# A change to a kernel

A Trainium2 kernel in raw Bass. Each change is traced through the code before it is run; then its result is given, and at the end why.

## The inputs

From the reference program:

~~~python
D_MODEL = 2048
BATCH = 1
SEQ = 256
DEPTH = 1
DEC_BATCH = 8
DEC_SEQ = 1
PAST_LEN = 2048
PAGE_SIZE = 128
A_HEADS = 4
A_DK = 128
A_DV = 128
A_WIDTH = A_HEADS * A_DV
B_HEADS = 8
B_DK = 128
B_DV = 128
B_WIDTH = B_HEADS * B_DV
C_BLOCKS = 8
C_WIDTH = 512
C_BLOCK = C_WIDTH // C_BLOCKS
RG_C = 8.0
CONV_W = 4
MIX_WIDTH = A_WIDTH + B_WIDTH + C_WIDTH
D_FF = -(-8 * D_MODEL // (3 * 256)) * 256
CHUNK = 64
NORM_EPS = 1e-6
L2_EPS = 1e-6
IN_SIZES = (A_HEADS * A_DK, A_HEADS * A_DK, A_WIDTH, A_WIDTH,
            B_HEADS * B_DK, B_HEADS * B_DK, B_WIDTH, B_WIDTH,
            B_HEADS, B_HEADS,
            C_WIDTH, C_WIDTH)
IN_TOTAL = sum(IN_SIZES)
kernel_name = "hybrid_hgrn2_gdn_rglru_decode_step"
~~~

The reference program's inputs, by name, type and shape:

~~~text
x_prompt: float32 [1, 256, 2048]
x_sample: float32 [8, 1, 2048]
state_hgrn: float32 [1, 8, 4, 128, 128]
state_gdn: float32 [1, 8, 8, 128, 128]
state_gdn_conv: float32 [1, 8, 3, 3072]
state_rglru_h: float32 [1, 8, 512]
state_rglru_conv: float32 [1, 8, 3, 512]
ln_mix_pre: float32 [1, 2048]
ln_mix_post: float32 [1, 2048]
ln_ffn_pre: float32 [1, 2048]
ln_ffn_post: float32 [1, 2048]
w_in: float32 [1, 2048, 7184]
w_out: float32 [1, 2048, 2048]
a_lb_logits: float32 [1, 512]
a_norm: float32 [1, 128]
b_conv_w: float32 [1, 4, 3072]
b_A_log: float32 [1, 8]
b_dt_bias: float32 [1, 8]
b_norm: float32 [1, 128]
c_conv_w: float32 [1, 4, 512]
c_conv_b: float32 [1, 512]
c_wa: float32 [1, 8, 64, 64]
c_ba: float32 [1, 512]
c_wx: float32 [1, 8, 64, 64]
c_bx: float32 [1, 512]
c_lam: float32 [1, 512]
w_gate: float32 [1, 2048, 5632]
w_up: float32 [1, 2048, 5632]
w_down: float32 [1, 5632, 2048]
~~~

## The kernel

This version passes the check below. Parts that the changes do not touch are left out, as marked.

~~~python
from contextlib import ExitStack
from math import log
import concourse.bass as bass
from concourse import mybir
F32 = mybir.dt.float32
F32R = mybir.dt.float32r
ALU = mybir.AluOpType
ACT = mybir.ActivationFunctionType
AX = mybir.AxisListType
ds = bass.ds
P = 128
L = 256
NB = 8
T = L + NB
# ... lines 15 to 26 left out
LEVELS = 7
CONVW = 4
XW = 3 + L + NB * CONVW
# ... lines 30 to 48 left out
def hybrid_layer(nc, x_prompt, x_sample, state_hgrn, state_gdn, state_gdn_conv, state_rglru_h, state_rglru_conv,
# ... lines 50 to 54 left out
    with ExitStack() as ctx:
        at = [16640]
        place = {}
        def put(name, shape, dt=F32, offset=None):
            size = 4
            for s in shape[1:]:
                size *= s
            if offset is None:
                offset = at[0]
                at[0] += -(-size // 32) * 32
            assert offset + size <= 229368, (name, offset + size)
            place[name] = offset
            return nc.alloc_sbuf_tensor_at(name, [*shape], dt, offset=offset)
# ... lines 68 to 75 left out
        masks = put("masks", [P, 1 + LEVELS, P])
# ... lines 77 to 81 left out
        ident = masks[:, 0, :]
        eps = consts[:, 0:1]
        overlay = at[0]
# ... lines 85 to 92 left out
        hist_b = put("hist_b", [P, NB, 3, 24])
        gates = put("gates", [P, 6, 4, 4])
        sgates = put("sgates", [P, 2, 4, 16])
        lamc = put("lamc", [P, 2, 4])
# ... lines 97 to 102 stand in the diff
        nrm = put("nrm", [P, 2, 2, T])
        oT = put("oT", [P, 2, T])
        nwT = put("nwT", [P, 2, P])
        decay = put("decay", [P, 4, P])
        eb = put("eb", [P, 4, P])
        kb = put("kb", [P, 4, P])
# ... lines 109 to 112 left out
        QK = put("QK", [P, 4, P])
        TT = put("TT", [P, 4, P])
        u = put("u", [P, 4, P])
        Ss = put("Ss", [P, 16, P])
# ... lines 117 to 120 left out
        TM = rsv[:, 512:1024].rearrange("p (x t) -> p x t", x=4)
        lev = put("lev", [P, LEVELS, 512], offset=place["decay"])
        prod = sqv[:, 0:1024].rearrange("p (l t) -> p l t", l=8)
        attT = TT
        qA = u[:, :, :].rearrange("p (j c) t -> p j (c t)", j=2)
        q_s = small[:, 2, :]
        v_s = small[:, 4, :]
        bA = sqv[:, 0:512].rearrange("p (x t) -> p x t", x=4)
# ... lines 129 to 134 stand in the diff
        wbd = put("wbd", [P, 2, 4, P])
        xtok = [put("xtok0", [P, D], offset=place["kb"]), put("xtok1", [P, D], offset=place["sq"]),
                put("xtok2", [P, D], offset=place["AT"])]
        xn = put("xn", [P, 3, D], offset=place["cat_hi"])
        hF = put("hF", [P, KT, T], offset=place["cat_hi"])
        stage = put("stage", [P, 8, P], offset=place["nrm"])
        bab = put("bab", [16, T], offset=place["decay"])
        gw = put("gw", [P, KT, 16], offset=place["cat_hi"] + 12 * D)
        gw_hi = put("gw_hi", [P, KT, 16], F32R, offset=place["cat_hi"] + 12 * D + 1024)
        gw_lo = put("gw_lo", [P, KT, 16], F32R, offset=place["cat_hi"] + 12 * D + 2048)
        xss = put("xss", [P, 2, 3], offset=place["decay"] + 3840)
        gt = put("gt", [P, 3, 16], offset=place["decay"] + 2048)
        zz = put("zz", [P, 6, 28], offset=place["decay"] + 2304)
        sel = put("sel", [8, 2, 8, 8], offset=place["decay"] + 3072)
        bcA = put("bcA", [P, 8], offset=place["decay"] + 3648)
        bcD = put("bcD", [P, 8], offset=place["decay"] + 3680)
        gb = put("gb", [P, 2, 16], offset=place["decay"] + 3712)
        mixg = put("mixg", [P, KT, T], offset=place["decay"])
        rows = put("rows", [P, 4, P], offset=place["sq"])
        hid_hi = put("hid_hi", [P, FT, T], F32R, offset=overlay)
        hid_lo = put("hid_lo", [P, FT, T], F32R, offset=overlay + FT * T * 4)
        after = overlay + 2 * FT * T * 4
        sqo = put("sqo", [P, 2, 2, T], offset=after)
        sacc = put("sacc", [P, 2, T], offset=after + 32 * T)
        sgate = put("sgate", [P, 2, T], offset=after + 16 * T)
        hidF = put("hidF", [P, 2, T], offset=after + 24 * T)
        ffg = put("ffg", [P, KT, T], offset=place["act_lo"])
        ytok = put("ytok", [P, 3, D], offset=overlay)
        ps = ctx.enter_context(nc.psum_tensor("ps", [P, 8, 512], F32))
        def acc(par):
            return ps[:, 2 * par:2 * par + 2, 0:T]
        def quad(bank):
            return ps[:, bank, :].rearrange("p (x t) -> p x t", x=4)
# ... lines 168 to 192 left out
        mx = {n: sem("mx_" + n) for n in (
# ... lines 194 to 202 left out
            "kb",
# ... lines 204 to 209 left out
            "at",
# ... lines 211 to 224 left out
            "oc",
            "ks",
            "qkp",
# ... lines 228 to 233 stand in the diff
            "osq",
            "oss",
            "oln",
# ... lines 237 to 243 left out
        a_ = {n: sem("ha_" + n) for n in (
# ... lines 245 to 257 left out
            "at",
# ... lines 259 to 282 left out
        def _(sp):
# ... lines 284 to 288 left out
            def load(c, slot, src, first=False):
                if not first:
                    sp.wait_ge(lo_done, c - RING + 1)
                sp.dma_start(raw[:, slot], src).then_inc(raw_in[slot], 16)
# ... lines 293 to 317 left out
            sp.dma_start(bcA[:, :], b_A_log.broadcast_to([P, 8])).then_inc(bc_in, 16)
            sp.dma_start(bcD[:, :], b_dt_bias.broadcast_to([P, 8])).then_inc(bc_in, 16)
# ... lines 320 to 347 left out
            for q in range(4):
                cols = slice(512 * q, 512 * q + 512)
                for t, n in enumerate((P, P, NB)):
                    dst = y_prompt[0, t * P:(t + 1) * P, cols] if t < 2 else y_sample[:, 0, cols]
# ... lines 352 to 355 left out
                    sp.dma_start(dst, ytok[0:n, t, cols]).then_inc(y_out, 16)
            sp.wait_ge(y_out, 16 * 12)
        @block.gpsimd
        def _(pool):
# ... lines 360 to 388 left out
            def history(n, slot, tile0, is_c=False):
                if not isinstance(n, int) or n > 0:
                    pool.wait_ge(conv_done, n)
                hv = params[:, C_HIST:C_HIST + 96].rearrange("p (b j k) -> p b j k", j=3, k=4) if is_c else hist_b
                wv = params[:, C_CONV:C_CONV + 16].rearrange("p (j k) -> p j k", k=4) if is_c else \
                    params[:, B_CONV:B_CONV + 96].rearrange("p (j k) -> p j k", k=24)
                for t in range(2):
                    dst = xraw[:, slot, t, 3 + L:XW].rearrange("p (b j) -> p b j", j=CONVW)
                    src = hv[:, :, :, ds(tile0 + t, 1)].rearrange("p b j o -> p b (j o)")
                    pool.tensor_copy(dst[:, :, 0:3], src).then_inc(hist_in, 1)
# ... lines 399 to 402 left out
            def states(n, k, src):
                if not isinstance(n, int) or n > 0:
                    pool.wait_ge(mx["st"], 64 * n)
                settled()
                for j in range(2):
# ... lines 408 to 414 stand in the diff
                    pool.dma_start(dst_s[0, :, ds(2 * k + j, 1)].rearrange("b o d e -> d (b o) e"),
                                   Ss[:, 8 * j:8 * j + 8, :]).then_inc(mx["st"], 16)
                    pool.dma_start(dst_p[0, 0, ds(2 * k + j, 1)].rearrange("o d e -> d (o e)"),
                                   S[:, j, 1, :]).then_inc(mx["st"], 16)
            def b_mixer(n, between=None):
                states(n, n, state_gdn)
                pool.wait_ge(mx["dec"], n + 1)
                pool.tensor_tensor(decay[:, :, :], decay[:, :, :],
                                   upper[:, :].unsqueeze(1).broadcast_to([P, 4, P]), ALU.mult).then_inc(mx["cau"], 1)
                pool.wait_ge(mx["at"], 2 * n + 2)
                for l in range(2, LEVELS + 1):
# ... lines 426 to 431 left out
                    pool.tensor_tensor(AL, AT[:, :, :], masks[:, l, :].unsqueeze(1).broadcast_to([P, 4, P]),
# ... lines 433 to 440 left out
            for w, src in enumerate((c_wa, c_wx)):
                for h in range(2):
                    pool.dma_start(wbd[64 * h:64 * h + 64, w, :, 64 * h:64 * h + 64],
                                   src[0, h:8:2].rearrange("n i j -> i n j")).then_inc(wbd_in, 16)
# ... lines 445 to 465 left out
            for b in range(NB):
                src = rows[24 * b:24 * b + 24, 1] if b < 5 else rows[24 * (b - 5):24 * (b - 5) + 24, 2]
                pool.dma_start(o_gconv_s[0, b, 2].rearrange("(k p) -> k p", p=P), src).then_inc(tl_out, 16)
# ... lines 469 to 478 left out
        def _(pe):
# ... lines 480 to 499 left out
            pe.transpose(ps[:, 6, 0:112], stage[0:112, 0], ident[0:112, 0:112]).then_inc(par0_pe, 1)
# ... lines 501 to 522 left out
            def turn_x(q):
# ... lines 524 to 527 left out
                for k in range(4):
                    last = pe.transpose(ps[:, TURN_BANKS[q % 3], k * P:k * P + n],
                                        xtok[t][0:n, (k0 + k) * P:(k0 + k) * P + P], ident[0:n, 0:n])
# ... lines 531 to 545 left out
            def turn_gates():
                pe.wait_ge(st_dve, 7)
                for t in range(3):
                    n = P if t < 2 else NB
                    last = pe.transpose(ps[0:n, 6, 16 * t:16 * t + 16], bab[0:16, t * P:t * P + n], ident[0:16, 0:16])
                last.then_inc(st_pe, 1)
            def gating():
                pe.wait_ge(st_dve, 31)
                g2 = gt[:, 0:2, 8:16]
# ... lines 555 to 560 stand in the diff
                    if not isinstance(n, int) or n > 0:
                        pe.wait_ge(mx["ors"], n)
                    for i in range(4):
                        last = pe.matmul(ps[:, 4 + i, 0:T], ones[:, :], sq[:, i], start=True, stop=True)
                    last.then_inc(mx["ss"], 1)
                if hp == 3:
                    pe.wait_ge(mx["ln"], n + 1)
                    pe.wait_ge(mx["pair"], 2 * n + 2)
                    for x in range(4):
                        pe.matmul(ps[:, 4, x * P:x * P + P], pair[:, F_G, x:x + 1].broadcast_to([P, P]), upper[:, :],
                                  start=True, stop=True)
                    for x in range(4):
                        pe.matmul(ps[:, 5, x * P:x * P + P], pair[:, F_BETA, x:x + 1].broadcast_to([P, P]), ident,
                                  start=True, stop=True)
                    for x in range(4):
                        last = pe.transpose(ps[:, 7, x * P:x * P + P],
                                            qkv[:, 2, x // 2, (x % 2) * P:(x % 2) * P + P], ident)
                    last.then_inc(mx["bc"], 1)
                if hp == 5:
                    pe.wait_ge(mx["nrm"], 2 * n + 2)
                    for x in range(4):
                        last = pe.transpose(ps[:, 6, x * P:x * P + P],
                                            nrm[:, 1, x // 2, (x % 2) * P:(x % 2) * P + P], ident)
                    last.then_inc(mx["tr"], 1)
                if 7 <= hp <= 10:
# ... lines 586 to 588 left out
                    for x in range(4 * hp - 28, 4 * hp - 24):
                        last = pe.matmul(ps[:, 7, 2 * x:2 * x + 2], Ss[:, x, :],
                                         nrm[:, :, x // 8, L + x % 8], start=True, stop=True)
                    if hp == 10:
                        last.then_inc(mx["ks"], 1)
                if hp == 6:
                    pe.wait_ge(mx["kb"], n + 1)
                    pe.wait_ge(mx["eb"], n + 1)
                    pe.wait_ge(mx["d"], 2 * n + 2)
                    for x in range(4):
                        kn = nrm[:, 1, x // 2, (x % 2) * P:(x % 2) * P + P]
                        pe.matmul(ps[:, 4, x * P:x * P + P], kn, kb[:, x, :], start=True, stop=True)
# ... lines 601 to 606 stand in the diff
                if 12 <= hp <= 23:
                    l = 2 + (hp - 12) // 2
                    if hp % 2 == 0:
                        pe.wait_ge(mx["al"], 6 * n + l - 1)
                        pe.wait_ge(mx["t"], 12 * n + 2 * l - 3)
                        for x in range(4):
                            last = pe.matmul(ps[:, 4, x * P:x * P + P], AL[:, x, :], TM[:, x, :], start=True, stop=True)
                        last.then_inc(mx["x"], 1)
                    else:
                        pe.wait_ge(mx["xc"], 6 * n + l - 1)
                        for x in range(4):
                            last = pe.matmul(ps[:, 5, x * P:x * P + P], XM[:, x, :], TT[:, x, :], start=True, stop=True)
                        if l == LEVELS - 1:
                            for x in range(4):
                                last = pe.matmul(ps[:, 6, x * P:x * P + P], TT[:, x, :], XM[:, x, :],
# ... lines 622 to 636 stand in the diff
                        pe.matmul(ps[:, 4, j * P:j * P + P], TT[:, 2 * j, :], vb[:, 2 * j, :], start=True, stop=True)
                    for j in range(2):
                        last = pe.matmul(ps[:, 5, j * P:j * P + P], kbe[:, 2 * j + 1, :], TT[:, 2 * j + 1, :],
# ... lines 640 to 647 left out
                if hp == 26:
                    pe.wait_ge(mx["s1c"], n + 1)
                    for j in range(2):
                        o = ps[:, 4, 256 + j * P:256 + j * P + P]
                        pe.matmul(o, TT[:, 2 * j + 1, :], vb[:, 2 * j + 1, :], start=True, stop=False)
                        last = pe.matmul(o, nwT[:, j, :], S[:, j, 0, :], start=False, stop=True)
                    last.then_inc(mx["u1"], 1)
                if hp == 27:
# ... lines 656 to 659 left out
                    for x in range(4):
                        o = ps[:, 6, x * P:x * P + P]
                        last = pe.matmul(o, u[:, x, :], QK[:, x, :], start=True, stop=(x % 2 == 0))
# ... lines 663 to 673 left out
            def a_step(hp, n, k):
                if hp == 8:
                    pe.wait_ge(a_["wp"], 2 * k + 1)
                    pe.wait_ge(mx["ors"], n)
                    for x in range(4):
                        pe.transpose(ps[:, 6, x * P:x * P + P], kend_f[:, x, :], ident)
                    for x in range(4):
# ... lines 681 to 705 stand in the diff
                    pe.matmul(ps[:, b0, 0:P], nrm[:, 0, x // 2, t], qA[:, x // 2, t], start=True, stop=True)
                    for l in range(1, LEVELS + 1):
                        w = lev[:, l - 1, x * P:x * P + P]
                        last = pe.matmul(ps[:, b0 + l // 4, (l % 4) * P:(l % 4) * P + P], w, w, start=True, stop=True)
                    last.then_inc(a_["at"], 1)
                if 24 <= hp <= 26:
                    if hp == 24:
                        pe.wait_ge(a_["pr"], 8 * k + 8)
                    for x in range((0, 6, 11)[hp - 24], (6, 11, 16)[hp - 24]):
                        last = pe.matmul(ps[:, 7, x:x + 1], Ss[:, x, :], q_s[:, x:x + 1], start=True, stop=True)
# ... lines 716 to 803 left out
            pe.transpose(ps[0:80, 6, 3 * P:4 * P], tc[:, 0:80], ident).then_inc(tl_pe, 1)
# ... lines 805 to 870 left out
        def _(act):
            def A(out, in_, f=ACT.Copy, **kw):
                return act.activation(out, in_, f, **kw)
# ... lines 874 to 931 left out
            def evac_conv(g, par, n, slot, tail, tile0):
                acc_ready(g)
                act.wait_ge(hist_in, 4 * n + 4)
                A(xraw[:, slot, :, 3:3 + L], acc(par)[:, :, 0:L]).then_inc(raw_q, 1)
                new = xraw[:, slot, :, 3 + L:XW].rearrange("p t (b j) -> p t b j", j=CONVW)[:, :, :, 3]
                A(new, acc(par)[:, :, L:T]).then_inc(raw_q, 1)
                A(tail[:, 0:11, ds(tile0, 2)], acc(par)[:, :, L - 3:T].rearrange("p t k -> p k t"))\
                    .then_inc(drained[par], 1)
            def silu_conv(n, which, f=ACT.Silu):
                act.wait_ge(conv_done, n + 1)
                A(qkv[:, which, :, 0:L], conv[:, :, 0:L], f).then_inc(silu_done, 1)
                A(qkv[:, which, :, L:T], conv[:, :, L + 3:CW:CONVW], f).then_inc(silu_done, 1)
# ... lines 944 to 949 stand in the diff
                last.then_inc(mx["sdec"], 1)
            def b_step(pos, n):
                first = isinstance(n, int) and n == 0
# ... lines 953 to 965 left out
                if pos == 2:
                    act.wait_ge(mx["d"], 2 * n + 1)
                    A(eb[:, :, :], quad(4), ACT.Exp).then_inc(mx["eb"], 1)
                if pos == 3:
                    act.wait_ge(mx["d"], 2 * n + 2)
                    A(decay[:, :, :], decay[:, :, :], ACT.Exp).then_inc(mx["dec"], 1)
                if 6 <= pos <= 11:
# ... lines 973 to 978 stand in the diff
                        act.wait_ge(mx["pair"], 2 * n + 2)
                    decay_states(n, pos - 6, spair[:, 0, :])
                if pos == 12:
                    act.wait_ge(mx["u0"], n + 1)
                    A(u[:, 0:4:2, :], quad(4)[:, 0:2]).then_inc(mx["u0c"], 1)
                    A(nwT[:, :, :], quad(5)[:, 0:2], scale=-1.0).then_inc(mx["u0c"], 1)
                    act.wait_ge(mx["s1"], n + 1)
                    A(S[:, :, 0, :], quad(6)[:, 0:2]).then_inc(mx["s1c"], 1)
                if pos == 13:
                    act.wait_ge(mx["u1"], n + 1)
                    A(u[:, 1:4:2, :], quad(4)[:, 2:4]).then_inc(mx["u1c"], 1)
                finish(pos, n)
            def finish(pos, n):
                if pos == 13:
                    act.wait_ge(mx["so"], n + 1)
                    A(oT[:, :, 0:L], ps[:, 6, :].rearrange("p (j t) -> p j t", j=2)).then_inc(mx["oc"], 1)
# ... lines 995 to 1004 left out
            def a_step(pos, n, k):
                if pos == 0:
# ... lines 1007 to 1009 left out
                    A(nrm[:, 1], qkv[:, 1], ACT.Abs).then_inc(a_["ln"], 1)
                    act.wait_ge(a_["ln"], 3 * k + 1)
                    A(nrm[:, 1], nrm[:, 1], ACT.Exp, scale=-1.0).then_inc(a_["ln"], 1)
                    act.wait_ge(a_["ln"], 3 * k + 2)
                    A(nrm[:, 1], nrm[:, 1], ACT.Ln, bias=1.0).then_inc(a_["ln"], 1)
                if pos == 1:
                    act.wait_ge(a_["lf"], 2 * k + 1)
                    A(small[:, 0, :].rearrange("p (j b) -> p j b", j=2), nrm[:, 1, :, L:T], ACT.Exp).then_inc(a_["fs"], 1)
                    act.wait_ge(a_["lf"], 2 * k + 2)
                    A(nrm[:, 0], nrm[:, 0], ACT.Exp).then_inc(a_["k"], 1)
                if pos in (3, 5):
                    h = slice(0, 4) if pos == 3 else slice(4, 7)
                    act.wait_ge(a_["d"], 14 * k + (8 if pos == 3 else 14))
                    A(lev[:, h], lev[:, h], ACT.Exp).then_inc(a_["e"], 1)
                if pos == 2:
                    act.wait_ge(a_["b"], 4 * k + 4)
                    for x in range(4):
                        A(kend_f[:, x, :], bA[:, x, :], ACT.Exp, scale=-1.0, bias=bA[:, x, P - 1:P]).then_inc(a_["ex"], 1)
                    A(nwT[:, :, :], bA[:, 1:4:2, :], ACT.Exp).then_inc(a_["ex"], 1)
                    A(small[:, 1, 0:4], bA[:, :, P - 1], ACT.Exp).then_inc(a_["ex"], 1)
                if pos == 4:
# ... lines 1031 to 1036 stand in the diff
                        act.wait_ge(a_["fs"], k + 1)
                    decay_states(n, pos - 4, small[:, 0, :])
                if pos == 12:
                    act.wait_ge(mx["s1"], n + 1)
                    A(S[:, :, 0, :], quad(4)[:, 0:2]).then_inc(mx["s1c"], 1)
                finish(pos, n)
            def round_(r, kind, prev, mixer):
                for pos in range(SLOTS):
# ... lines 1045 to 1059 left out
                    if kind == "b" and pos in (6, 10, 14):
                        if not isinstance(r, int) or r > 0:
                            act.wait_ge(mx["nrm"], 2 * r)
                            if pos == 14:
                                act.wait_ge(mx["us"], 6 * r)
# ... lines 1065 to 1080 left out
            def free_qkv(r, q):
                n = r - 1
                if n < B_ROUNDS:
                    act.wait_ge(mx["nrm"], 2 * n + 2)
                    if q == 2:
                        act.wait_ge(mx["us"], 6 * n + 6)
# ... lines 1087 to 1121 left out
            def rg_step(pos):
# ... lines 1123 to 1125 left out
                if pos == 1:
# ... lines 1127 to 1132 left out
                    for t in range(4):
                        A(ca[:, t], nrm[:, t // 2, t % 2], ACT.Exp, scale=lamc[:, 0, t:t + 1]).then_inc(c_["a"], 1)
                    for t in range(4):
                        A(cth[:, t], nrm[:, t // 2, t % 2], ACT.Tanh, scale=lamc[:, 1, t:t + 1]).then_inc(c_["a"], 1)
# ... lines 1137 to 1156 left out
            def out_norm(n, bank):
                act.wait_ge(o_pe, n + 1)
                A(rbc[:, :], ps[:, bank, 0:T], ACT.Ln, scale=1.0 / D, bias=eps).then_inc(o_r, 1)
# ... lines 1160 to 1220 left out
        def _(dve):
            mul, add, sub = ALU.mult, ALU.add, ALU.subtract
            tt, stt, tsc = dve.tensor_tensor, dve.scalar_tensor_tensor, dve.tensor_scalar
            def lo(c, slot):
                dve.wait_ge(hi_done, c + 1)
                tt(w_lo[:, slot], raw[:, slot], w_hi[:, slot].bitcast(F32), sub).then_inc(lo_done, 1)
            for i, (t, n) in enumerate(((2, NB), (0, P), (1, P))):
# ... lines 1228 to 1233 left out
            for q in range(4):
                if q < AHEAD:
                    lo(q, q)
                for k in range(4 * q, 4 * q + 4):
                    dve.wait_ge(xn_hi, k + 1)
                    stt(act_lo[:, k], ps[:, 2 + k % 4, 0:T], params[:, G_MIX_PRE + k:G_MIX_PRE + k + 1],
                        act_hi[:, k].bitcast(F32), mul, sub).then_inc(xn_lo, 1)
            dve.wait_ge(gw_s, 1)
            tt(gw_lo[:, :, :], gw[:, :, :], gw_hi[:, :, :].bitcast(F32), sub).then_inc(gw_s, 1)
            def parameters():
                dve.wait_ge(st_pe, 1)
                dve.tensor_copy(params[:, 112:PCOLS], ps[:, 6, 112:PCOLS]).then_inc(st_dve, 1)
                hv = hist_b[:, :, :, :].rearrange("p b j k -> p (b j k)")
                dve.tensor_copy(hv[:, 0:512], ps[:, 7, :]).then_inc(st_dve, 1)
                dve.tensor_copy(hv[:, 512:576], ps[:, 4, 0:64]).then_inc(st_dve, 1)
# ... lines 1249 to 1254 stand in the diff
                dve.wait_ge(raw_pe, q + 1)
                dve.tensor_copy(xT[:, k0:k0 + 4, t * P:t * P + n], quad(TURN_BANKS[q % 3])[:, :, 0:n])\
                    .then_inc(raw_cp, 1)
            def gating():
# ... lines 1259 to 1265 left out
                tt(z, gt[:, :, 8:16], bcD[:, :].unsqueeze(1).broadcast_to([P, 3, 8]), add)
# ... lines 1267 to 1273 left out
                link(tsc(zz[:, 2, :], zz[:, 1, :], 2.0, None, add))
# ... lines 1275 to 1297 left out
            def gating_table():
                dve.wait_ge(st_act, 11)
                gbv = gb[:, :, :].rearrange("p a (c k j) -> p a c k j", c=2, k=4)
                for c in range(2):
                    gv = gates[:, :, :, c:4:2]
                    dve.tensor_copy(gv[:, F_B], gbv[:, 0, c])
                    tt(gv[:, F_KEND], gbv[:, 1, c], gbv[:, 0, c], sub).then_inc(st_dve, 1)
# ... lines 1305 to 1332 left out
            def b_step(pos, n):
# ... lines 1334 to 1340 left out
                if pos == 1:
                    dve.wait_ge(mx["rs"], n + 1)
                    rv = rs[:, :, :].rearrange("p (a j) t -> p a j t", a=2)
                    stt(nrm[:, 0], qkv[:, 0], float(P) ** -0.5, rv[:, 0], mul, mul).then_inc(mx["nrm"], 1)
                    tt(nrm[:, 1], qkv[:, 1], rv[:, 1], mul).then_inc(mx["nrm"], 1)
                if pos == 2:
                    dve.wait_ge(mx["bc"], n + 1)
                    dve.wait_ge(mx["pair"], 2 * n + 2)
                    dve.wait_ge(mx["nrm"], 2 * n + 2)
                    tt(decay[:, :, :], quad(4), up4(F_B), sub).then_inc(mx["d"], 1)
                    dve.wait_ge(mx["d"], 2 * n + 1)
                    tsc(decay[:, :, :], decay[:, :, :], 0.0, None, ALU.min).then_inc(mx["d"], 1)
                    kn = nrm[:, 1, :, 0:L]
                    tt(kb[:, :, :].rearrange("p (j c) t -> p j (c t)", j=2), kn,
                       ps[:, 5, :].rearrange("p (j t) -> p j t", j=2), mul).then_inc(mx["kb"], 1)
                    tt(vb[:, :, :], quad(7), up4(F_BETA), mul).then_inc(mx["tm"], 1)
                    dve.wait_ge(mx["tr"], n + 1)
                    tt(k_end[:, :, :], quad(6), up4(F_KEND), mul).then_inc(mx["tm"], 1)
                    tt(kbe[:, :, :], quad(6), up4(F_BETAEXP), mul).then_inc(mx["tm"], 1)
                if pos == 3:
                    dve.wait_ge(mx["eb"], n + 1)
                    tt(eb[:, :, :].rearrange("p (j c) t -> p j (c t)", j=2), nrm[:, 0, :, 0:L],
                       eb[:, :, :].rearrange("p (j c) t -> p j (c t)", j=2), mul).then_inc(mx["qe"], 1)
                    tt(small[:, 0, :].rearrange("p (j b) -> p j b", j=2), nrm[:, 0, :, L:T], nrm[:, 1, :, L:T], mul)\
                        .then_inc(mx["qkp"], 1)
                if pos == 4:
                    dve.wait_ge(mx["g"], n + 1)
                    dve.wait_ge(mx["cau"], n + 1)
                    tt(AT[:, :, :], quad(4), decay[:, :, :], mul).then_inc(mx["at"], 1)
                    dve.wait_ge(mx["at"], 2 * n + 1)
                    m1 = masks[:, 1, :].unsqueeze(1).broadcast_to([P, 4, P])
                    tt(AL, AT[:, :, :], m1, mul).then_inc(mx["qe"], 1)
                    dve.wait_ge(mx["qe"], 2 * n + 2)
                    tt(TT[:, :, :], ident.unsqueeze(1).broadcast_to([P, 4, P]), AL, sub).then_inc(mx["tt"], 1)
# ... lines 1375 to 1380 stand in the diff
                    if l == LEVELS - 1:
                        tt(TM, TM, quad(6), sub).then_inc(mx["t"], 1)
                    tt(TT[:, :, :], TT[:, :, :], quad(5), sub).then_inc(mx["t"], 1)
                    if l < LEVELS - 1:
                        dve.wait_ge(mx["t"], 12 * n + 2 * l - 2)
                        dve.transpose(TM, TT[:, :, :]).then_inc(mx["t"], 1)
                if pos == 6:
                    dve.wait_ge(mx["ks"], n + 1)
                    dve.wait_ge(mx["qk"], n + 1)
                    kq = ps[:, 7, 0:32].rearrange("p (x two) -> p x two", two=2)
                    n5 = 6 * n
                    tt(small[:, 2, :], kq[:, :, 1], spair[:, 0, :], mul).then_inc(mx["us"], 1)
                    tt(small[:, 4, :], kq[:, :, 0], spair[:, 0, :], mul).then_inc(mx["us"], 1)
                    dve.tensor_copy(small[:, 5, :], ps[:, 7, 32:48]).then_inc(mx["us"], 1)
                    dve.wait_ge(mx["us"], n5 + 1)
                    v_s = qkv[:, 2, :, L:T]
                    j2 = lambda a: a.rearrange("p (j b) -> p j b", j=2)
                    tt(j2(small[:, 2, :]), v_s, j2(small[:, 2, :]), sub).then_inc(mx["us"], 1)
# ... lines 1399 to 1409 stand in the diff
                    after(mx["st"], 64 * n)
# ... lines 1411 to 1422 stand in the diff
                dve.wait_ge(mx["og"], 2 * n + 1)
                tt(oT[:, :, :], oT[:, :, :], qkv[:, 3], mul).then_inc(mx["og"], 1)
                dve.wait_ge(mx["og"], 2 * n + 2)
                dve.tensor_copy(cat_hi[:, ds(tile0, 2)], oT[:, :, :]).then_inc(mx["ohi"], 1)
                dve.wait_ge(mx["ohi"], n + 1)
                tt(cat_lo[:, ds(tile0, 2)], oT[:, :, :], cat_hi[:, ds(tile0, 2)].bitcast(F32), sub)\
                    .then_inc(mx["olo"], 1)
            def a_step(pos, n, k):
                if pos == 0:
                    dve.wait_ge(mx["so"], n)
                    dve.wait_ge(a_["ln"], 3 * k + 3)
                    dve.tensor_copy(qA, qkv[:, 0, :, 0:L]).then_inc(a_["q"], 1)
                    dve.tensor_copy(q_s.rearrange("p (j b) -> p j b", j=2), qkv[:, 0, :, L:T]).then_inc(a_["q"], 1)
                    dve.tensor_copy(v_s.rearrange("p (j b) -> p j b", j=2), qkv[:, 2, :, L:T]).then_inc(a_["q"], 1)
                    stt(nrm[:, 1], qkv[:, 1], 0.0, nrm[:, 1], ALU.min, sub).then_inc(a_["lf"], 1)
                    dve.wait_ge(a_["lf"], 2 * k + 1)
                    tt(nrm[:, 0], nrm[:, 1], qkv[:, 1], sub).then_inc(a_["lf"], 1)
# ... lines 1440 to 1445 stand in the diff
                    two = lambda a: a.rearrange("p (j c) t -> p j (c t)", j=2)
                    tt(two(kend_f), two(kend_f), nrm[:, 0, :, 0:L], mul).then_inc(a_["wp"], 1)
                    dve.wait_ge(a_["q"], 3 * k + 3)
                    tt(nwT[:, :, :], nwT[:, :, :], qA[:, :, P:L], mul).then_inc(a_["wp"], 1)
                if pos in (1, 2, 3):
                    dve.wait_ge(a_["b"], 4 * k + 4)
                    for l in ((0, 1, 2), (3, 4), (5, 6))[pos - 1]:
                        m = 1 << l
                        v = lambda a: a.rearrange("p (n h m) -> p n h m", h=2, m=m)
                        bv = v(sqv[:, 0:512])
                        mid = bv[:, :, 0, m - 1:m].broadcast_to([P, 256 // m, m])
# ... lines 1457 to 1463 stand in the diff
                    dve.wait_ge(a_["q"], 3 * k + 3)
                    for l in ((0,), (1, 2), (3, 4), (5, 6))[pos - 4]:
                        m = 1 << l
                        h = lambda a: a.rearrange("p (n h m) -> p n h m", h=2, m=m)
                        for half, src in ((0, nrm[:, 0]), (1, qA)):
                            for_j = lev[:, l].rearrange("p (j n h m) -> p j n h m", j=2, h=2, m=m)[:, :, :, half]
                            sv = src[:, :, 0:L].rearrange("p j (n h m) -> p j n h m", h=2, m=m)[:, :, :, half]
                            tt(for_j, for_j, sv, mul).then_inc(a_["w"], 1)
                if pos in (8, 9, 10, 11):
                    x = pos - 8
                    b0 = 4 + 2 * (x % 2)
                    dve.wait_ge(a_["at"], 4 * k + x + 1)
                    if x:
                        dve.wait_ge(a_["rd"], 4 * k + x)
                    for h in range(2):
                        tt(prod[:, 4 * h:4 * h + 4], quad(b0 + h), masks[:, 4 * h:4 * h + 4, :], mul)\
                            .then_inc(a_["pr"], 1)
                    dve.wait_ge(a_["pr"], 8 * k + 2 * x + 2)
                    dve.tensor_reduce(attT[:, x, :], prod.rearrange("p l t -> p t l"), AX.X, ALU.add)\
                        .then_inc(a_["rd"], 1)
                if pos == 13:
                    dve.wait_ge(mx["so"], n + 1)
                    dve.wait_ge(mx["st"], 64 * n)
                    for j in range(2):
                        stt(S[:, j, 1, :], S[:, j, 0, :], small[:, 1, 2 * j + 1:2 * j + 2], quad(5)[:, 2 + j],
                            mul, add).then_inc(mx["s2"], 1)
# ... lines 1490 to 1534 left out
            def add_squares(n, k):
# ... lines 1536 to 1538 left out
                tt(sacc[:, :, :], sacc[:, :, :], sqo[:, k % 2], add).then_inc(o_acc, 1)
            def rg_step(pos):
                if pos == 1:
# ... lines 1542 to 1545 left out
                    stt(cm[:, :, :], cm[:, :, :], 1.0, cth[:, :, :], add, mul).then_inc(c_["x"], 1)
                if pos == 3:
# ... lines 1548 to 1557 left out
                    tt(sq[:, :, L:T], ca[:, :, L:T], h0, mul).then_inc(c_["h"], 1)
                    dve.wait_ge(c_["h"], 2)
                    tt(sq[:, :, L:T], sq[:, :, L:T], cm[:, :, L:T], add).then_inc(c_["h"], 1)
# ... lines 1561 to 1566 left out
                    tt(cat_lo[:, 12:16], cm[:, :, :], cat_hi[:, 12:16].bitcast(F32), sub).then_inc(c_["lo"], 1)
# ... lines 1568 to 1591 left out
            def residual(t):
                h = slice(t, t + 2)
                tt(mixg[:, h], mixg[:, h], rbc[:, :].unsqueeze(1).broadcast_to([P, 2, T]), mul).then_inc(o_h, 1)
                dve.wait_ge(o_h, t + 1)
                tt(xT[:, h], xT[:, h], mixg[:, h], add).then_inc(o_h, 1)
# ... lines 1597 to 1606 left out
            def gate_scale(g, used, par=0):
# ... lines 1608 to 1610 left out
                tt(sgate[:, :, :], acc(par), rbc[:, :].unsqueeze(1).broadcast_to([P, 2, T]), mul).then_inc(drained[0], 1)
# ... lines 1612 to 1621 left out
            def hid_lo_(g):
                dve.wait_ge(ff_hi, g + 1)
                tt(hid_lo[:, ds(2 * g, 2)], hidF[:, :, :], hid_hi[:, ds(2 * g, 2)].bitcast(F32), sub).then_inc(nz_lo, 1)
            for i in range(1, 4):
# ... lines 1626 to 1628 left out
                tt(hF[:, 0:4], hF[:, 0:4], hF[:, 4 * i:4 * i + 4], add).then_inc(nz_acc, 1)
# ... lines 1630 to 1668 left out
            def scale(i):
                h = slice(2 * i, 2 * i + 2)
                tt(ffg[:, h], ffg[:, h], rbc[:, :].unsqueeze(1).broadcast_to([P, 2, T]), mul).then_inc(o_y, 1)
# ... lines 1672 to 1704 left out
~~~

## The check

Each version is built for the chip and then run in the instruction-level simulator with its race detector on. The run must end, and the outputs must be finite and agree with the reference within bounds. A version can fail by a data race, a semaphore race, a deadlock, NaN or inf, wrong values, a read of memory that it has not written, or a refusal by the build. The simulator fills memory that was never written with NaN and refuses most reads of bytes that still belong to an earlier tile.

## Change 1, to the kernel above

~~~diff
--- before.py
+++ after.py
@@ -97,6 +97,7 @@
         pair = put("pair", [P, 6, 4])
         spair = put("spair", [P, 2, 16])
         small = put("small", [P, 6, 16])
+        pick = put("pick", [P, 4])
         S = put("S", [P, 2, 2, P])
         sq = put("sq", [P, 4, T])
         rs = put("rs", [P, 4, T])
@@ -129,6 +130,14 @@
         kend_f = sqv[:, 512:1024].rearrange("p (x t) -> p x t", x=4)
         v_tm = rsv[:, 0:512].rearrange("p (x t) -> p x t", x=4)
         ke_tm = rsv[:, 512:1024].rearrange("p (x t) -> p x t", x=4)
+        k_rows = [put("kz_b", [P, 4, 8, 4], F32R, offset=place["decay"]),
+                  put("kz_a", [P, 4, 8, 4], F32R, offset=place["QK"])]
+        u_rows = [put("uz_b", [P, 4, 8, 4], F32R, offset=place["decay"] + 512),
+                  put("uz_a", [P, 4, 8, 4], F32R, offset=place["QK"] + 512)]
+        k_st = [put("kst_b", [P, P], F32R, offset=place["decay"] + 1024),
+                put("kst_a", [P, P], F32R, offset=place["QK"] + 1024)]
+        u_mv = [put("umv_b", [P, 4, P], F32R, offset=place["kb"]),
+                put("umv_a", [P, 4, P], F32R, offset=place["hist_b"])]
         ca = put("ca", [P, 4, T], offset=place["decay"])
         cth = put("cth", [P, 4, T], offset=place["decay"] + 4 * 4 * T)
         cm = put("cm", [P, 4, T], offset=place["decay"] + 8 * 4 * T)
@@ -228,6 +237,11 @@
             "qk",
             "us",
             "sdec",
+            "kz",
+            "uz",
+            "rw",
+            "kr",
+            "um",
             "ub",
             "sn",
             "os",
@@ -408,7 +422,7 @@
                     pool.dma_start(Ss[:, 8 * j:8 * j + 8, :],
                                    src[0, :, ds(2 * k + j, 1)].rearrange("b o d e -> d (b o) e")).then_inc(mx["ld"], 16)
             def store(n, k, dst_s, dst_p):
-                pool.wait_ge(mx["sn"], 16 * n + 16)
+                pool.wait_ge(mx["sn"], 4 * n + 4)
                 pool.wait_ge(mx["s2"], 2 * n + 2)
                 settled()
                 for j in range(2):
@@ -555,6 +569,22 @@
                 pe.matmul(ps[:, 6, 64:80], upper[:, :], g2, start=True, stop=True)
                 pe.matmul(ps[:, 6, 80:96], ones[:, :], g2, start=True, stop=True)
                 pe.matmul(ps[:, 6, 128:256], ones[0:8, :], sel[:, :, :, :], start=True, stop=True).then_inc(st_pe, 1)
+            def turn_rows(n, a, bank):
+                pe.wait_ge(mx["kz"], 2 * n + 2)
+                pe.wait_ge(mx["uz"], 2 * n + 2)
+                for z, src in enumerate((k_rows[a], u_rows[a])):
+                    last = pe.transpose(ps[:, bank, z * P:z * P + P],
+                                        src[:, :, :, :].bitcast(F32).rearrange("p g s i -> p (g s i)"), ident)
+                last.then_inc(mx["rw"], 1)
+            def outer(n, a, g):
+                if g == 0:
+                    pe.wait_ge(mx["kr"], n + 1)
+                    pe.wait_ge(mx["um"], n + 1)
+                else:
+                    pe.wait_ge(mx["sn"], 4 * n + g)
+                rows_g = slice(32 * g, 32 * g + 12)
+                pe.matmul(ps[:, 7, :], k_st[a][rows_g, :], u_mv[a][rows_g, :, :], start=True, stop=True)\
+                    .then_inc(mx["ub"], 1)
             def b_step(hp, n):
                 if hp == 1:
                     pe.wait_ge(mx["sq"], n + 1)
@@ -601,6 +631,9 @@
                         last = pe.matmul(ps[:, 5, x * P:x * P + P], kn,
                                          nrm[:, 0, x // 2, (x % 2) * P:(x % 2) * P + P], start=True, stop=True)
                     last.then_inc(mx["g"], 1)
+                if hp == 13:
+                    pe.wait_ge(mx["us"], 6 * n + 5)
+                    turn_rows(n, 0, 7)
                 if hp == 11:
                     pe.wait_ge(mx["qkp"], n + 1)
                     pe.matmul(ps[:, 7, 32:48], ones[:, :], small[:, 0, :], start=True, stop=True).then_inc(mx["qk"], 1)
@@ -622,15 +655,7 @@
                                                  start=True, stop=True)
                         last.then_inc(mx["p"], 1)
                 if hp in (15, 17, 19, 21):
-                    i = (hp - 15) // 2
-                    pe.wait_ge(mx["us"], 6 * n + 5)
-                    if i:
-                        pe.wait_ge(mx["sn"], 16 * n + 4 * i)
-                    for x in range(4):
-                        last = pe.matmul(ps[:, 7, x * P:x * P + P],
-                                         small[:, 3, 4 * i + x:4 * i + x + 1].broadcast_to([P, P]), ident,
-                                         start=True, stop=True)
-                    last.then_inc(mx["ub"], 1)
+                    outer(n, 0, (hp - 15) // 2)
                 if hp == 24:
                     pe.wait_ge(mx["t"], 12 * n + 12)
                     for j in range(2):
@@ -681,25 +706,18 @@
                         last = pe.transpose(ps[:, 7, x * P:x * P + P],
                                             qkv[:, 2, x // 2, (x % 2) * P:(x % 2) * P + P], ident)
                     last.then_inc(a_["tr"], 1)
+                    turn_rows(n, 1, 4)
                 if hp in (10, 12, 14, 16):
-                    i = (hp - 10) // 2
-                    if i:
-                        pe.wait_ge(mx["sn"], 16 * n + 4 * i)
-                    else:
+                    if hp == 10:
                         pe.wait_ge(a_["tm"], 2 * k + 2)
-                    for x in range(4):
-                        y = 4 * i + x
-                        last = pe.matmul(ps[:, 7, x * P:x * P + P],
-                                         v_s[:, y:y + 1].broadcast_to([P, P]), ident,
-                                         start=True, stop=True)
-                    last.then_inc(mx["ub"], 1)
+                    outer(n, 1, (hp - 10) // 2)
                 if hp in (16, 18, 20, 22):
                     x = (hp - 16) // 2
                     b0 = 4 + 2 * (x % 2)
                     if x == 0:
                         pe.wait_ge(a_["w"], 14 * k + 14)
                     if x == 1:
-                        pe.wait_ge(mx["sn"], 16 * n + 16)
+                        pe.wait_ge(mx["sn"], 4 * n + 4)
                     if x >= 2:
                         pe.wait_ge(a_["pr"], 8 * k + 2 * x - 2)
                     t = slice((x % 2) * P, (x % 2) * P + P)
@@ -944,6 +962,9 @@
             def evac_plain(g, par, which, f):
                 acc_ready(g)
                 A(qkv[:, which], acc(par), f).then_inc(drained[par], 1)
+            def stationary(n, a, bank):
+                act.wait_ge(mx["rw"], n + 1)
+                A(k_st[a][:, :], ps[:, bank, 0:P]).then_inc(mx["kr"], 1)
             def decay_states(n, i, factor):
                 for x in range(4 * i, 4 * i + 4):
                     last = A(Ss[:, x, :], Ss[:, x, :], scale=factor[:, x:x + 1])
@@ -973,6 +994,8 @@
                     l = pos - 4
                     act.wait_ge(mx["x"], 6 * n + l - 1)
                     A(XM, quad(4)).then_inc(mx["xc"], 1)
+                if pos == 6:
+                    stationary(n, 0, 7)
                 if 6 <= pos <= 9:
                     if pos == 6:
                         act.wait_ge(mx["ks"], n + 1)
@@ -1031,6 +1054,7 @@
                     act.wait_ge(a_["tr"], k + 1)
                     A(v_tm, quad(7)).then_inc(a_["tm"], 1)
                     A(ke_tm, quad(6)).then_inc(a_["tm"], 1)
+                    stationary(n, 1, 4)
                 if 4 <= pos <= 7:
                     if pos == 4:
                         act.wait_ge(mx["ld"], 32 * n + 32)
@@ -1249,6 +1273,7 @@
                 for i in range(3):
                     dve.memset(small[:, i, :], 0.0).then_inc(st_dve, 1)
                 dve.wait_ge(st_dve, 3)
+                dve.tensor_reduce(pick[:, :], ident.rearrange("p (a i) -> p i a", i=4), AX.X, ALU.add)
             def residual_copy(q):
                 t, k0 = q // 4, 4 * (q % 4)
                 n = P if t < 2 else NB
@@ -1375,6 +1400,8 @@
                     dve.wait_ge(mx["tt"], n + 1)
                     dve.transpose(TM, TT[:, :, :]).then_inc(mx["t"], 1)
                     tt(QK[:, :, :], quad(5), decay[:, :, :], mul).then_inc(mx["at"], 1)
+                    dve.wait_ge(mx["at"], 2 * n + 2)
+                    split_k(n, 0, nrm[:, 1, :, L:T])
                 if 6 <= pos <= 11:
                     l = pos - 4
                     dve.wait_ge(mx["p"], 6 * n + l - 1)
@@ -1399,11 +1426,13 @@
                     dve.wait_ge(mx["us"], n5 + 4)
                     tt(small[:, 3, :], small[:, 2, :], spair[:, 1, :], mul).then_inc(mx["us"], 1)
                     dve.wait_ge(mx["us"], n5 + 5)
+                    split_u(n, 0, small[:, 3, :])
                     tt(small[:, 5, :], small[:, 5, :], small[:, 3, :], mul).then_inc(mx["us"], 1)
                     dve.wait_ge(mx["us"], n5 + 6)
                     tt(oT[:, :, L:T], j2(small[:, 4, :]), j2(small[:, 5, :]), add).then_inc(mx["os"], 1)
+                    moving(n, 0, 7)
                 if 7 <= pos <= 10:
-                    state_update(n, pos - 7, nrm[:, 1])
+                    state_update(n, pos - 7)
                 if pos == 13:
                     dve.wait_ge(mx["so"], n + 1)
                     dve.wait_ge(mx["s1c"], n + 1)
@@ -1411,12 +1440,29 @@
                     for j in range(2):
                         stt(S[:, j, 1, :], S[:, j, 0, :], pair[:, F_EEND, 2 * j + 1:2 * j + 2],
                             quad(5)[:, 2 + j], mul, add).then_inc(mx["s2"], 1)
-            def state_update(n, i, k_f):
+            def by_group(a):
+                return a.rearrange("p j (h i) -> p j h i", h=2)
+            def split_columns(n, dst, src, twice, once, name):
+                d = dst[:, :, :, :].rearrange("p (j h) s i -> p j h s i", j=2)
+                f = dst[:, :, :, :].bitcast(F32).rearrange("p (j h) s i -> p j h s i", j=2)
+                for t in twice:
+                    last = dve.tensor_copy(d[:, :, :, t], by_group(src))
+                last.then_inc(mx[name], 1)
+                dve.wait_ge(mx[name], 2 * n + 1)
+                tt(f[:, :, :, once], by_group(src), f[:, :, :, 0], sub).then_inc(mx[name], 1)
+            def split_k(n, a, src):
+                split_columns(n, k_rows[a], src, (0, 1), 2, "kz")
+            def split_u(n, a, src):
+                split_columns(n, u_rows[a], src.rearrange("p (j b) -> p j b", j=2), (0, 2), 1, "uz")
+            def moving(n, a, bank):
+                dve.wait_ge(mx["rw"], n + 1)
+                tt(u_mv[a][:, :, :], ps[:, bank, P:2 * P].unsqueeze(1).broadcast_to([P, 4, P]),
+                   pick[:, :].unsqueeze(2).broadcast_to([P, 4, P]), mul).then_inc(mx["um"], 1)
+            def state_update(n, i):
                 dve.wait_ge(mx["sdec"], 4 * n + i + 1)
                 dve.wait_ge(mx["ub"], 4 * n + i + 1)
-                for x in range(4 * i, 4 * i + 4):
-                    stt(Ss[:, x, :], ps[:, 7, (x % 4) * P:(x % 4) * P + P],
-                        k_f[:, x // 8, L + x % 8:L + x % 8 + 1], Ss[:, x, :], mul, add).then_inc(mx["sn"], 1)
+                g = slice(4 * i, 4 * i + 4)
+                tt(Ss[:, g, :], Ss[:, g, :], quad(7), add).then_inc(mx["sn"], 1)
             def finish(n, tile0, gain):
                 dve.wait_ge(mx["ors"], n + 1)
                 stt(oT[:, :, :], oT[:, :, :], params[:, gain:gain + 1], rs[:, 0:2], mul, mul).then_inc(mx["og"], 1)
@@ -1440,6 +1486,12 @@
                     for x in range(4):
                         dve.tensor_tensor_scan(bA[:, x, :], ones[:, :], nrm[:, 1, x // 2, (x % 2) * P:(x % 2) * P + P],
                                                0.0, mul, add).then_inc(a_["b"], 1)
+                if pos == 2:
+                    split_k(n, 1, nrm[:, 0, :, L:T])
+                    dve.wait_ge(a_["q"], 3 * k + 3)
+                    split_u(n, 1, v_s)
+                if pos == 4:
+                    moving(n, 1, 4)
                 if pos == 3:
                     dve.wait_ge(a_["ex"], 6 * k + 6)
                     dve.wait_ge(a_["k"], k + 1)
@@ -1457,7 +1509,7 @@
                         tt(v(lev[:, l])[:, :, 0], mid, bv[:, :, 0], sub).then_inc(a_["d"], 1)
                         tt(v(lev[:, l])[:, :, 1], bv[:, :, 1], mid, sub).then_inc(a_["d"], 1)
                 if 5 <= pos <= 8:
-                    state_update(n, pos - 5, nrm[:, 0])
+                    state_update(n, pos - 5)
                 if pos in (4, 5, 6, 7):
                     dve.wait_ge(a_["e"], 2 * k + (1 if pos < 6 else 2))
                     dve.wait_ge(a_["k"], k + 1)
~~~

### Trace

1. The hunks in diff order.
 - SBUF: `pick` [P,4] is added. `k_rows`, `u_rows`, `k_st` and `u_mv` are laid over `decay`/`kb` (b) and `QK`/`hist_b` (a).
 - Semaphores: `kz`, `uz`, `rw`, `kr`, `um` are new. `store` now waits `sn` 4n+4.
 - PE: `turn_rows` and `outer` are new. In `b_step`, hp 13 calls `turn_rows(n, 0, 7)`, and hp 15, 17, 19, 21 call `outer`. In `a_step`, hp 8 turns rows into bank 4, hp 10 to 16 call `outer`, and the x == 1 wait becomes `sn` 4n+4.
 - ACT: `stationary` is added at b pos 6 and in the a `v_tm` step.
 - DVE: `pick` reduce; `split_k` after QK; `split_u` and `moving` at b pos 6; a pos 2 and pos 4; `state_update` becomes one add per group.

2. Overlay sizes. `kz_b` takes 4·8·4·4 = 512 bytes at `decay`+0, `uz_b` +512 to +1024, `kst_b` +1024 to +1536, inside the 2048 bytes of `decay`. `umv_b` is 4·128·4 = 2048 bytes, exactly `kb`. `umv_a` needs 2048 of `hist_b`'s 8·3·24·4 = 2304. New space is 32 bytes for `pick`.

3. Is `decay` still needed when `kz_b` is written? Its last reader is the QK product, which increments `at`; `dve.wait_ge(mx["at"], 2 * n + 2)` stands before `split_k`. Pool's multiply on `decay` was awaited through `cau`. ACT writes `kst_b` after `rw`, which follows `kz` on PE, so the same line orders it. `kb` was read by PE at hp 6 ahead of `g`, which DVE awaited at pos 4. These overlays are ordered.

4. Do columns s = 3..7 of the row buffers matter? They hold old `decay` or `QK` values, so the bytes were written under the older name. Transposition puts (g, s, i) on partition 32g+4s+i. `rows_g = slice(32 * g, 32 * g + 12)` takes s = 0, 1, 2 only, so the stale rows never enter `outer`'s matmul.

5. Products. k columns are (hi, hi, lo) and u columns (hi, lo, hi), giving hi·hi + hi·lo + lo·hi. `pick` sums ident over a, so `pick[p, i]` is 1 where p mod 4 = i; the moving row (g, s, i) is nonzero only in block i. Group g yields columns x = 4g+i, matching `Ss[:, 4i:4i+4]`. Column order: j outer, h, i gives x = 8j+4h+i, g = 2j+h. The arithmetic agrees.

6. Counts. `sn` rises once per `state_update`, four per mixer; the waits 4n+g and 4n+4 agree. `kz` and `uz` rise per round by 2, since only the last copy increments before the subtraction. `ub` rises four times.

7. Now the order of waits in round n = 0 of the b mixer. PE at hp 13 runs the body of `b_step` from top to bottom. The printed order is `if hp == 6`, then the new
 `if hp == 13: pe.wait_ge(mx["us"], 6 * n + 5); turn_rows(n, 0, 7)`, then `if hp == 11`, then `if 12 <= hp <= 23`. In that last block hp = 13 gives l = 2 + 1//2 = 2, the odd branch, which issues `XM`·`TT` into bank 5 and ends in `last.then_inc(mx["p"], 1)`. Thus p reaches 1 only after PE passes `us` >= 5 and `uz` >= 2.

8. Who raises `us` to 5? DVE at pos 6. For pos = 6 its body first enters `if 6 <= pos <= 11: l = pos - 4` with `dve.wait_ge(mx["p"], 6 * n + l - 1)`, which is 6·0 + 2 - 1 = 1. Only further down comes `if pos == 6:`, with the six `us` increments; the fifth is the write to `small[:, 3, :]`, and `split_u` follows it. So DVE needs p >= 1 before it raises `us` at all.

9. Question: does another increment let either side through? `p` is raised in the odd branch for l = 2..7, six per round, matching 6n; before hp 13 of round 0 it is 0. The printed `us` increments stand in DVE pos 6, six per round, matching 6n; before pos 6 `us` is 0. For n = 0 PE wants 5 of `us` and DVE wants 1 of `p`. Nothing printed satisfies either one early.

10. Question: could the queue run past the wait? The Trainium skill's TensorE page states that matmuls start and complete in program order and that only weight loads are pulled ahead, so the l = 2 matmul behind the `us` wait cannot slip in front of it. ScalarE/VectorE queues are strict FIFO per the PSUM page, so the pos 6 `us` operations cannot pass the `p` wait.

11. Comparison with the removed code: the `us` wait sat at hp 15, after that step's own l = 3 block, so by then p was already 2. The move to hp 13 placed it ahead of the l = 2 product. The cycle is PE (`us`) → DVE (`p`) → PE.

12. ACT at pos 6 copies XM after `x` (hp 12), raising `xc`, and then waits `rw` in `stationary`; `rw` comes from the blocked `turn_rows`. ACT is stuck too but adds no way out.

13. Remaining places. In `a_step`, hp 8 waits `kz`/`uz` from DVE pos 2, and DVE pos 2 depends on `b`, `q`, `lf` rather than on hp 8; no like cycle shows there. `QK` for the a mixer is released through DVE's `mx["so"]` wait at pos 0. `k_st` and `u_mv` are written as F32R by ACT and DVE. The K = 12 slices start at 0, 32, 64, 96, which are legal row groups.

14. Weighing: the overlays, counts and arithmetic hold, but the first b mixer blocks PE at hp 13 and DVE at pos 6 on each other on every schedule. No earlier race, unwritten read or refusal was found in the printed lines. The forecast is a deadlock in the first mixer round.

Verdict before the run: it deadlocks (chance of passing: 4 in 100).

### Result

The version deadlocked.

~~~text
DeadlockException: Deadlock detected!
simulate(): machine quiescent with 16 timeline(s) still parked — deadlock:
  core 0 I-10259: parked on SemWait { wait: SyncWait { sync_type: semaphore, id: 164, ant_name: Some("mx_p"), wait_mode: sem_ge_imm, wait_value: Some(1), wait_reg: None }, receive_overhead_ns: 7 }
  core 0 I-1070: parked on SemWait { wait: SyncWait { sync_type: semaphore, id: 162, ant_name: Some("mx_x"), wait_mode: sem_ge_imm, wait_value: Some(2), wait_reg: None }, receive_overhead_ns: 35 }
  core 0 I-11682: parked on SemWait { wait: SyncWait { sync_type: semaphore, id: 105, ant_name: Some("lo_done"), wait_mode: sem_ge_reg, wait_value: None, wait_reg: Some("SP_tmp_309") }, receive_overhead_ns: 0 }
[cut]
~~~

## Trying a fix

Steps 7, 8 and 11 found it: `mx_p` at 1 is DVE's l = 2 wait, held behind PE's `us` wait at `hp == 13`. `mx_x` at 2 is likely Pool's, and `lo_done` is SP's. The l = 2 product has to be issued before `turn_rows`.

~~~diff
--- before.py
+++ after.py
@@ -632,7 +632,4 @@
                                          nrm[:, 0, x // 2, (x % 2) * P:(x % 2) * P + P], start=True, stop=True)
                     last.then_inc(mx["g"], 1)
-                if hp == 13:
-                    pe.wait_ge(mx["us"], 6 * n + 5)
-                    turn_rows(n, 0, 7)
                 if hp == 11:
                     pe.wait_ge(mx["qkp"], n + 1)
@@ -655,4 +652,7 @@
                                                  start=True, stop=True)
                         last.then_inc(mx["p"], 1)
+                if hp == 13:
+                    pe.wait_ge(mx["us"], 6 * n + 5)
+                    turn_rows(n, 0, 7)
                 if hp in (15, 17, 19, 21):
                     outer(n, 0, (hp - 15) // 2)
~~~

PE now raises `p` to 6n+1 before it waits for `us`, so DVE can finish `split_u`, and `rw` then frees ACT and `moving`. No count or byte changes. Left-out slot order could still close a cycle through ACT's wait for `rw`. The hidden `a_step` is a risk too: at pos 2 `split_k` reads `nrm[:, 0]` with no printed wait on `a_["k"]`, and likely rests on the weight splits' `hi_done` waits. A pass is still the likelier end. Chance of passing: 72 in 100.

The patched version failed with a data race.

~~~text
PsumBankConflict: PSUM bank conflict (core 0): Activation READ(ps) and the earlier DVE READ(ps) both use PSUM bank 7, partitions 0-31, and nothing orders them: the earlier instruction is DVE instruction #164 and engine Activation is only synchronized with DVE instructions through #161. Two engines may not access one 2048-byte PSUM bank within the same 32-partition quadrant at the same time, reads included and whether or not their bytes overlap (here partitions 0-127 on DVE and 0-127 on Activation): the bank is one single-ported RAM per partition and the hardware does not arbitrate. On trn2 the NEFF runs to completion and NRT reports TRAINIUM_NC_ERROR_TYPE_PSUM_COLLISION (NRT_EXEC_COMPLETED_WITH_ERR, code 1004), a colliding read can return corrupted data and a colliding Activation or DVE write is mostly dropped; measured for every pairing of a PE write, an Activation read or write and a DVE read or write in one block, clean across quadrants and across banks. Order the two with a semaphore wait, or put them on different banks. (neuron-cc's scheduler fences such pairs, in a pass concour
~~~

### A second try, on top of the first

The first fault is gone, and another one that it hid now shows. `turn_rows` puts the k rows and the u rows in one bank and raises `rw` once. ACT's `stationary` and DVE's `moving` both wait only for `rw`, then read bank 7. Activation knows DVE through #161, likely the `uz` subtraction; the two `small`/`oT` operations follow, so #164 is `moving`. The change brought both readers in. A repair has to put one read after the other. `kr` is raised by ACT's copy, so a wait for n + 1 in `moving` orders both the bank 7 and the bank 4 use, and ACT needs nothing from `moving` first. A like gap stands at `a_step` pos 2: `split_k` reads `nrm[:, 0]` without waiting for ACT's `Exp`, so it takes the `a_["k"]` wait that pos 3 has.

~~~diff
--- before.py
+++ after.py
@@ -1456,4 +1456,5 @@
                 split_columns(n, u_rows[a], src.rearrange("p (j b) -> p j b", j=2), (0, 2), 1, "uz")
             def moving(n, a, bank):
+                dve.wait_ge(mx["kr"], n + 1)
                 dve.wait_ge(mx["rw"], n + 1)
                 tt(u_mv[a][:, :, :], ps[:, bank, P:2 * P].unsqueeze(1).broadcast_to([P, 4, P]),
@@ -1488,4 +1489,5 @@
                                                0.0, mul, add).then_inc(a_["b"], 1)
                 if pos == 2:
+                    dve.wait_ge(a_["k"], k + 1)
                     split_k(n, 1, nrm[:, 0, :, L:T])
                     dve.wait_ge(a_["q"], 3 * k + 3)
~~~

`kr` rises once per mixer, after ACT has read the bank, so n + 1 is the right count and the two reads no longer meet. ACT reaches `stationary` through `rw`, which needs no `moving`, so no cycle closes. `a_["k"]` needs only DVE's pos 0 work. The remaining risk is a third fault: the overlays on `hist_b` and `QK` depend on left-out lines, and the three-term products have yet to meet the value bounds. Chance of passing: 73 in 100.

The patched version passed the check.

The pass confirms that the program ends without a reported race and within the value bounds; it was not run on a chip. It cures both reported faults: the l = 2 product is issued before the `us` wait, and DVE's read of the bank follows ACT's. "A repair has to put one read after the other" is too narrow: the k rows and the u rows on different banks would also do, as the message says. The `a_["k"]` wait stands where the printed lines show none. Left-out waits, such as those on `hi_done`, may already order that read, so whether it was needed is not shown, and no run tested it alone. "needs only DVE's pos 0 work" is false: DVE's `lf` there follows `a_["ln"]`, which ACT raises. Attributions to Pool, `uz` and `moving` were guesses.

## Why change 1 failed

The deciding rule comes from the code: a wait placed before the only increment that can lead to it never ends. Before the change, PE's `us` wait stood at hp 15, behind the products that DVE needed first. A chip would hang as well: the Trainium skill's page on debugging hangs lists unsatisfiable semaphore waits as a cause.

The second rule is the Trainium skill's PSUM page: two engines may not use one bank in the same quadrant at once, two reads included. A shared wait for the producer orders neither reader against the other. Before the change the bank 7 products that feed the state update had DVE as their one reader, in `state_update`, so no such pair existed.

The trace in hindsight. The forecast of a deadlock was right. Steps 7 and 8 decided it, and they hold. The first try's run bears them out: with the l = 2 product issued before `turn_rows`, the run got far enough for DVE and ACT both to read bank 7. Step 12 fits but is not shown, because the printed message names no `rw` wait.

The trace passed over one further fault and one possible one. The first was the pair of reads after `rw`, in bank 7 for the b mixer and bank 4 for the a mixer; the first try's run reported it for bank 7. The possible one is at a pos 2, where `split_k` reads what ACT rewrites in place with Exp, and step 13's list of dependences lacks `a_["k"]`. No run reported that one, and left-out lines may order it. The patched version orders both.

To carry over. When a change moves a cross-engine wait to an earlier step, list what that engine emits after it in the same step, and check that the awaited engine does not need one of those increments first. When one increment releases two engines, check that they do not then use the same PSUM bank in the same quadrant with nothing to order one use after the other.
